# A change to a kernel

A Trainium2 kernel in Tile for eight cores. Each change is traced through the code before it is run; then its result is given, and at the end why.

## The inputs

From the reference program:

~~~python
D_MODEL = 1024
BATCH = 1
SEQ = 1024
DEPTH = 1
D_MIX = D_MODEL
HEAD_DIM = 128
GM_HEADS = 4
GM_WIDTH = GM_HEADS * HEAD_DIM
GM_CHUNK = 128
DN_HEADS = 4
DN_DK = 128
DN_DV = 128
DN_KEY = DN_HEADS * DN_DK
DN_VAL = DN_HEADS * DN_DV
DN_CHUNK = 64
CONV_W = 4
D_IN = 2 * GM_WIDTH + 2 * DN_KEY + 2 * DN_VAL + 2 * DN_HEADS
N_EXPERTS = 32
TOP_K = 4
D_FF = D_MODEL
SWIGLU_LIMIT = 7.0
SWIGLU_ALPHA = 1.702
MOE_BLOCK = 128
EPS = 1e-6
kernel_name = "hymba_gmlp_gdn_moe_layer"
_drawn_inputs = setup_float32
def setup_float32(seed: int = 0) -> dict:
    key = jax.random.key(0)
    ks = jax.random.split(key, 20)
    f32 = jnp.float32
    nrm = lambda k, shape, scale: jax.random.normal(k, shape, f32) * scale
    gain = lambda k, shape: 1.0 + 0.02 * jax.random.normal(k, shape, f32)
    dt = jnp.exp(jax.random.uniform(ks[8], (DEPTH, DN_HEADS), f32, np.log(1e-3), np.log(1e-1)))
    return {
        "x": nrm(ks[0], (BATCH, SEQ, D_MODEL), 1.0),
        "norm_mix_g": gain(ks[1], (DEPTH, D_MODEL)),
        "w_in": nrm(ks[2], (DEPTH, D_MODEL, D_IN), D_MODEL ** -0.5),
        "gm_norm_g": gain(ks[3], (DEPTH, GM_HEADS, HEAD_DIM)),
        "gm_ws": nrm(ks[4], (DEPTH, GM_HEADS, GM_CHUNK, GM_CHUNK), GM_CHUNK ** -0.5),
        "gm_bs": gain(ks[5], (DEPTH, GM_HEADS, GM_CHUNK)),
        "dn_conv_w": nrm(ks[6], (DEPTH, CONV_W, 3 * DN_KEY), CONV_W ** -0.5),
        "dn_a_log": jnp.log(jax.random.uniform(ks[7], (DEPTH, DN_HEADS), f32, 1.0, 16.0)),
        "dn_dt_bias": dt + jnp.log(-jnp.expm1(-dt)),
        "dn_norm_g": gain(ks[9], (DEPTH, DN_DV)),
        "w_out": nrm(ks[10], (DEPTH, D_MIX, D_MODEL), D_MIX ** -0.5),
        "norm_ffn_g": gain(ks[11], (DEPTH, D_MODEL)),
        "router_w": nrm(ks[12], (DEPTH, D_MODEL, N_EXPERTS), D_MODEL ** -0.5),
        "router_b": nrm(ks[13], (DEPTH, N_EXPERTS), 0.01),
        "exp_w_gu": nrm(ks[14], (DEPTH, N_EXPERTS, D_MODEL, 2 * D_FF), D_MODEL ** -0.5),
        "exp_b_gu": nrm(ks[15], (DEPTH, N_EXPERTS, 2 * D_FF), 0.01),
        "exp_w_down": nrm(ks[16], (DEPTH, N_EXPERTS, D_FF, D_MODEL), D_FF ** -0.5),
        "exp_b_down": nrm(ks[17], (DEPTH, N_EXPERTS, D_MODEL), 0.01),
        "final_norm_g": gain(ks[18], (D_MODEL,)),
    }
def setup_float32(seed=0):
    import zlib
    import numpy as np
    out = dict(_drawn_inputs(seed))
    spreads = {}
    factors = {'gm_norm_g': 2.924, 'exp_b_gu': 8.0, 'exp_b_down': 8.0, 'final_norm_g': 2.9}
    for name, (base, spread) in spreads.items():
        noise = np.random.default_rng([zlib.crc32(name.encode()), seed]).standard_normal(out[name].shape)
        drawn = base * np.exp(spread * noise) if base else spread * noise
        out[name] = __import__('jax').numpy.asarray(drawn.astype(out[name].dtype))
    for name, factor in factors.items():
        out[name] = (out[name] * factor).astype(out[name].dtype)
    return out
def setup_inputs():
    return {k: jnp.asarray(v).astype(jnp.bfloat16) for k, v in setup_float32(0).items()}
~~~

## The kernel

This version passes the check below. Parts that the changes do not touch are left out, as marked.

~~~python
import concourse.bass as bass
from concourse import mybir
from concourse.libnrt import PhysicalAddress, get_dma_mask_from_physical, logical_to_physical_core_id
F32 = mybir.dt.float32
BF = mybir.dt.bfloat16
U32 = mybir.dt.uint32
I32 = mybir.dt.int32
AF = mybir.ActivationFunctionType
OP = mybir.AluOpType
PSUM = bass.MemoryType.PSUM
GROUPS = [list(range(8))]
EPS = 1e-6
W = 256
NJ = W // 128
NEARLY = 5
NLATER = 3
TRASH = 1024
def input_shard_spec():
    ax = ("core_a", "core_b", "hbm")
    return {
        "exp_w_gu": (None, ax, None, None),
        "exp_b_gu": (None, ax, None),
        "exp_w_down": (None, ax, None, None),
    }
def kernel(tc, ins, outs):
    nc = tc.nc
    out = outs[0]
    V, A, G, T, S = nc.vector, nc.scalar, nc.gpsimd, nc.tensor, nc.sync
    pid = nc.partition_id()
    head = pid // 2
    half = pid % 2
    chunk = half * 4 + head
    hn_all = nc.dram_tensor("hn_all", [1024, 1024], BF)
    partial = [nc.dram_tensor(f"partial{n}", [1024 + 128, 512], BF) for n in range(2)]
    const_cm = tc.tile_pool(name="const", bufs=1)
    const = const_cm.__enter__()
    wpool_cm = tc.tile_pool(name="wexp", bufs=5)
    wpool = wpool_cm.__enter__()
    ps_cm = tc.tile_pool(name="ps", bufs=8, space=PSUM)
    psp = ps_cm.__enter__()
    def ps(shape, dt=F32):
        return psp.tile(shape, dt, name="psb", tag="psb")
    def cst(shape, dt, name):
        return const.tile(shape, dt, name=name, tag=name)
    tables = {"switch": None, "used": []}
    def nosync(first, then):
        tc.add_manual_dep(then.ins, first.ins.name,
                          mybir.DependencyInfo(mybir.DependencyClass.NoSync, mybir.DependencyReason.DATA),
                          reason="activation table")
    def table(name):
        sw = A.preload_act_table_set(name)
        for u in tables["used"]:
            nosync(u, sw)
        if tables["switch"] is not None:
            nosync(tables["switch"], sw)
        tables["switch"], tables["used"] = sw, []
    def act_fn(*args, **kw):
        r_ = A.activation(*args, **kw)
        nosync(tables["switch"], r_)
        tables["used"].append(r_)
        return r_
    def rsqrt(out_, in_, scale):
        p = out_.shape[0]
        act_fn(out_, in_, AF.Ln, bias=epsc[0:p, :], scale=scale)
        act_fn(out_, out_, AF.Exp, scale=-0.5)
    x = ins["x"]
    w3 = ins["w_in"][0].rearrange("(k p) c -> p k c", p=128)
    S1 = tc.tile_pool(name="s1", bufs=1)
    cur = [S1.__enter__()]
    def sb(shape, dt, name, tag=None):
        return cur[0].tile(shape, dt, name=name, tag=tag or name)
# ... lines 72 to 86 left out
    SE = tc.tile_pool(name="se", bufs=1, side="right")
# ... lines 88 to 91 left out
    rows = sb([32, 128], BF, "rows")
# ... lines 93 to 136 left out
    wexp = [[None] * 3 for _ in range(4)]
    def expert_part(n):
        e, i = n // 3, n % 3
        if i < 2:
            return ins["exp_w_gu"][0, e].rearrange("(k p) c -> p k c", p=128)[:, :, i * 1024:(i + 1) * 1024]
        return ins["exp_w_down"][0, e].rearrange("(k p) c -> p k c", p=128)
    def load_expert_part(n, pool, after=None):
        wtile = pool.tile([128, 8, 1024], BF, name="wexp", tag="wexp")
        if after is not None:
            G.tensor_copy(wtile[:, 0:8:4, 0:1], after)
        for k in range(0, 8, 4):
            S.dma_start(wtile[:, k:k + 4, :], expert_part(n)[:, k:k + 4, :])
        wexp[n // 3][n % 3] = wtile
# ... lines 150 to 156 left out
    id_bf = cst([128, 128], BF, "id_bf")
    G.affine_select(out=id_bf[:], in_=ones_bf[:], pattern=[[-1, 128]], compare_op=OP.is_equal,
                    fill=0.0, base=0, channel_multiplier=1)
# ... lines 160 to 165 left out
    G.affine_select(out=tri[:], in_=ones_f[:], pattern=[[1, 128]], compare_op=OP.is_ge, fill=0.0,
                    base=0, channel_multiplier=-1)
    G.affine_select(out=gtx[:], in_=ones_f[:], pattern=[[-1, 128]], compare_op=OP.is_ge, fill=0.0,
                    base=-1, channel_multiplier=1)
# ... lines 170 to 191 left out
        pt = ps([128, 4, 128], BF)
# ... lines 193 to 210 left out
        G.affine_select(out=v_, in_=v_, pattern=[[-2 * s_, nb], [0, 2 * s_]], compare_op=OP.is_ge, fill=0.0,
                        base=-s_, channel_multiplier=1)
        G.affine_select(out=v_, in_=v_, pattern=[[2 * s_, nb], [0, 2 * s_]], compare_op=OP.is_ge, fill=0.0,
                        base=2 * s_ - 1, channel_multiplier=-1)
        G.affine_select(out=v_, in_=v_, pattern=[[0, nb], [-1, 2 * s_]], compare_op=OP.is_ge, fill=0.0,
                        base=s_ - 1, channel_multiplier=0)
# ... lines 217 to 220 left out
    table("gelu_and_others")
    def project(i):
        pa = ps([128, 260])
        pb = ps([128, 256])
        for k in range(8):
            T.matmul(pa[:, 0:259], lhsT=wqkv[:, k, i, :], rhs=xT[:, k, 0:259], start=(k == 0), stop=(k == 7))
            T.matmul(pb[:], lhsT=wqkv[:, k, i, :], rhs=xT[:, k, 259:515], start=(k == 0), stop=(k == 7))
        A.activation(pre[:, i, 0:259], pa[:, 0:259], AF.Copy)
        V.tensor_copy(pre[:, i, 259:515], pb[:])
    def convolve(i):
        pc = ps([128, 512])
        for j in range(4):
            T.matmul(pc[:], lhsT=dg[:, i, j, :], rhs=pre[:, i, j:j + 512], start=(j == 0), stop=(j == 3))
        act_fn(th[:, i, :], pc[:], AF.Tanh)
        V.scalar_tensor_tensor(act[:, i, :], th[:, i, :], 1.0, pc[:], OP.add, OP.mult)
    zs = sb([128, 4, 128], F32, "zs")
    zt = sb([128, 4, 128], F32, "zt")
    def project_z(c):
        pz = ps([128, 130])
        for k in range(8):
            T.matmul(pz[:], lhsT=xT[:, k, 3 + c * 128:131 + c * 128], rhs=wz[:, k, :], start=(k == 0), stop=(k == 7))
        act_fn(zt[:, c, :], pz[:, 0:128], AF.Tanh, scale=0.5)
        V.scalar_tensor_tensor(zs[:, c, :], zt[:, c, :], 1.0, pz[:, 0:128], OP.add, OP.mult)
        V.tensor_copy(ab[:, c, :], pz[:, 128:130])
# ... lines 245 to 275 left out
    V.tensor_reduce(out=gss[:], in_=gsq[:].rearrange("p (h c) -> p h c", c=128), op=OP.add, axis=mybir.AxisListType.X)
# ... lines 277 to 286 left out
    V.tensor_tensor(wsT[:], pw[:], tri[:].unsqueeze(1).to_broadcast([128, 4, 128]), OP.mult)
    def gmlp_tail():
        pg = ps([128, 4, 128])
        for h in range(4):
            T.matmul(pg[:, h, :], lhsT=wsT[:, h, :], rhs=vn[:, h * 128:(h + 1) * 128], start=True, stop=True)
        mixa = sb([128, 4, 128], BF, "mixa")
        for h in range(4):
            V.scalar_tensor_tensor(mixa[:, h, :], pg[:, h, :], bs[:, h:h + 1], gu_[:, h * 128:(h + 1) * 128], OP.add, OP.mult)
        pm = ps([128, 4, 128], BF)
        for h in range(4):
            T.transpose(pm[:, h, :], mixa[:, h, :], id_bf[:])
        A.activation(mixT[:, 0:4, :], pm[:], AF.Copy)
# ... lines 299 to 302 left out
    bgu = cst([128, 64], F32, "bgu")
# ... lines 304 to 307 left out
    wpool2_cm = tc.tile_pool(name="wexp2", bufs=NLATER, reuse_waits="tile", side="right")
    wpool2 = wpool2_cm.__enter__()
    SG = tc.tile_pool(name="sg", bufs=1, reuse_waits="tile", side="right")
# ... lines 311 to 375 left out
    LT = sb([128, 4, 128], BF, "LT")
# ... lines 377 to 392 left out
    DD = [[sb([128, 2, 2, 128], BF, f"DD{g2}{i}") for i in range(2)] for g2 in range(2)]
# ... lines 394 to 422 left out
    Q = sb([128, 4, 128], BF, "Q")
    MT = sb([128, 4, 128], BF, "MT")
# ... lines 425 to 441 left out
    with tc.collective(replica_groups=GROUPS, shared_outs=[st_all[:]], sems=1) as cc:
        (recv,) = cc.sems
        inc = cc.remote_dma_broadcast_einops(st_all[:], st[:, 4, :], remote_sem=recv, repeat="R p f -> S p R f")
        cc.wait_inc(recv, inc, acquire=[st_all[:]])
    R = sb([128, 4, 128], BF, "R", "LT")
    po = ps([128, 4, 128])
# ... lines 448 to 474 left out
    with tc.collective(replica_groups=GROUPS, shared_outs=[rcv[:]], sems=1) as cc:
        (recv,) = cc.sems
        inc = cc.remote_dma_broadcast_einops(rcv[:], snd[:].rearrange("p c a f -> p (c a) f"), remote_sem=recv,
                                             rearrange="R p S f -> S p R f")
        cc.wait_inc(recv, inc, acquire=[rcv[:]])
    ph1 = [ps([128, 512]) for _ in range(2)]
    for n in range(2):
        for k in range(4):
            T.matmul(ph1[n][:], lhsT=mixT[:, k, :], rhs=wout[:, k, n * 512:(n + 1) * 512], start=(k == 0), stop=False)
    mixb = sb([128, 4, 128], BF, "mixb", "kb")
    V.tensor_copy(mixb[:].unsqueeze(2), rcv[:].rearrange("p (h a) f -> p h a f", a=2)[:, :, bass.ds(half, 1), :])
    zero = sb([128, 4, 128], BF, "zero", "wu")
    G.tensor_scalar(zero[:], mixb[:], 0.0, None, OP.mult)
    for n in range(2):
        S.dma_start(partial[n][:, :].rearrange("(c p) f -> p c f", p=128),
                    zero[:].rearrange("p h f -> p (h f)").unsqueeze(1).to_broadcast([128, 9, 512]))
    pm2 = ps([128, 4, 128], BF)
    for h in range(4):
        T.transpose(pm2[:, h, :], mixb[:, h, :], id_bf[:])
    V.tensor_copy(mixT[:, 4:8, :], pm2[:])
    h1 = cst([128, 1024], F32, "h1")
# ... lines 496 to 503 left out
        ns = slice(n * 512, (n + 1) * 512)
# ... lines 505 to 520 left out
    V.max(out=m8[:], in_=lg[:])
# ... lines 522 to 525 left out
    V.match_replace(out=rest[:], in_to_replace=m8[:], in_values=lg[:], imm_value=-3.0e38)
# ... lines 527 to 537 left out
    with tc.collective(replica_groups=GROUPS, shared_outs=[hn_all[:, :], g_all[:]], sems=2) as cc:
        r1, r2 = cc.sems
        i2 = cc.remote_dma_broadcast_einops(g_all[:], gate[:], remote_sem=r2, repeat="R p f -> S p R f")
        i1 = cc.remote_dma_broadcast_einops(hn_all[:, :], hn[:], remote_sem=r1, repeat="R p f -> S (R p) f")
        cc.wait_inc(r2, i2, acquire=[g_all[:]])
        cc.wait_inc(r1, i1, acquire=[hn_all[:, :]])
    pgt = ps([32, 128])
    T.transpose(pgt[:], gate[:], id_f[:])
    gT = cst([32, 128], BF, "gT")
    A.activation(gT[:], pgt[:], AF.Copy)
    SG.__exit__(None, None, None)
    S1.__exit__(None, None, None)
    def further_rounds():
        F1 = tc.tile_pool(name="over", bufs=1)
        fp = F1.__enter__()
        F2 = tc.tile_pool(name="over2", bufs=3)
        fq = F2.__enter__()
        def fb(shape, dt, name):
            return fp.tile(shape, dt, name="o_" + name, tag=name)
        V.tensor_scalar(nrf[:, 0, :], cnt[:], float(W), 1.0, OP.is_gt, OP.add)
        for r in range(2, 1024 // W):
            V.tensor_scalar(nrf[:, 1, :], cnt[:], float(W * r), None, OP.is_gt)
            V.tensor_tensor(nrf[:, 0, :], nrf[:, 0, :], nrf[:, 1, :], OP.add)
        V.tensor_copy(nri[:], nrf[:, 0, :])
        posc = fb([128, 8, 4], F32, "posc")
        V.tensor_copy(posc[:], posr[:])
        iox = fb([128, W], F32, "iox")
        G.iota(iox[:], pattern=[[1, W]], base=0, channel_multiplier=0, allow_small_or_imprecise_dtypes=True)
        r4 = fb([128, 8, 4, 4], BF, "r4")
        V.tensor_tensor(r4[:, :, :, 0], mk[:], pio[:].unsqueeze(2).to_broadcast([128, 8, 4]), OP.mult)
        V.tensor_tensor(r4[:, :, :, 1], mk[:], tio[:].unsqueeze(2).to_broadcast([128, 8, 4]), OP.mult)
        V.tensor_copy(r4[:, :, :, 2], mk[:])
        V.tensor_tensor(r4[:, :, :, 3], mk[:], gl[:], OP.mult)
        pe = fb([128, 8], F32, "pe")
        r4e = fb([128, 8, 4], BF, "r4e")
        be = fb([128, 16], F32, "be")
        Po = fb([128, 8, W], BF, "Po")
        slo = fb([128, NJ, 4], F32, "slo")
        ido = fb([128, 2, NJ], F32, "ido")
        idxo = fb([128, 2, NJ], I32, "idxo")
        tro = fb([128, NJ], F32, "tro")
        hgo = fb([128, NJ], F32, "hgo")
        XTo = fb([128, 8, W], BF, "XTo")
        HTo = fb([128, 8, W], BF, "HTo")
        yTo = fb([128, 8, W], BF, "yTo")
        go = fb([128, W], BF, "go")
        uo = fb([128, W], BF, "uo")
        so = fb([128, W], BF, "so")
        with tc.For_i(0, 4) as e:
            rounds = nc.values_load(nri[0:1, bass.ds(e, 1)], min_val=1, max_val=1024 // W)
            with tc.For_i(1, rounds) as _:
                V.tensor_scalar(posc[:, :, bass.ds(e, 1)], posc[:, :, bass.ds(e, 1)], -float(W), None, OP.add)
                V.tensor_copy(pe[:].unsqueeze(2), posc[:, :, bass.ds(e, 1)])
                V.tensor_copy(r4e[:].unsqueeze(2), r4[:, :, bass.ds(e, 1), :])
                V.tensor_copy(be[:], bgu[:, bass.ds(e * 16, 16)])
                pso = ps([128, NJ, 4])
                for t in range(8):
                    V.tensor_scalar(Po[:, t, :], iox[:], pe[:, t:t + 1], None, OP.is_equal)
                for j in range(NJ):
                    for t in range(8):
                        T.matmul(pso[:, j], lhsT=Po[:, t, j * 128:(j + 1) * 128], rhs=r4e[:, t, :], start=(t == 0), stop=(t == 7))
                V.tensor_copy(slo[:], pso[:])
                V.scalar_tensor_tensor(ido[:, 0, :], slo[:, :, 1], 128.0, slo[:, :, 0], OP.mult, OP.add)
                V.tensor_scalar(tro[:], slo[:, :, 2], -1.0, 1.0, OP.mult, OP.add)
                V.scalar_tensor_tensor(ido[:, 1, :], tro[:], pio_t[:], ido[:, 0, :], OP.mult, OP.add)
                V.tensor_copy(idxo[:], ido[:])
                V.tensor_scalar(hgo[:], slo[:, :, 3], 1.0 / 1.702, None, OP.mult)
                for j in range(NJ):
                    xg = fq.tile([128, 1024], BF, name="o_xg", tag="xg")
                    G.indirect_dma_start(out=xg[:], out_offset=None, in_=hn_all[:, :],
                                         in_offset=bass.IndirectOffsetOnAxis(ap=idxo[:, 0, j:j + 1].bitcast(U32), axis=0))
                    px = ps([128, 8, 128], BF)
                    for k in range(8):
                        T.transpose(px[:, k, :], xg[:, k * 128:(k + 1) * 128], id_bf[:])
                    V.tensor_copy(XTo[:, :, j * 128:(j + 1) * 128], px[:])
                for m in range(8):
                    pgu = ps([128, 2, W])
                    for i in range(2):
                        wt = fq.tile([128, 8, 1, 128], BF, name="o_wt", tag="wt")
                        S.dma_start(wt[:], ins["exp_w_gu"][0].rearrange("e (k p) c -> p k e c", p=128)[:, :, bass.ds(e, 1), i * 1024 + m * 128:i * 1024 + (m + 1) * 128])
                        for k in range(8):
                            T.matmul(pgu[:, i, :], lhsT=wt[:, k, 0, :], rhs=XTo[:, k, :], start=(k == 0), stop=(k == 7))
                    V.tensor_scalar(go[:], pgu[:, 0, :], be[:, m:m + 1], 7.0, OP.add, OP.min)
                    V.tensor_scalar(uo[:], pgu[:, 1, :], be[:, 8 + m:9 + m], 8.0, OP.add, OP.min)
                    act_fn(so[:], go[:], AF.Silu, scale=1.702)
                    V.scalar_tensor_tensor(HTo[:, m, :], uo[:], -6.0, so[:], OP.max, OP.mult)
                for m in range(8):
                    wt = fq.tile([128, 8, 1, 128], BF, name="o_wt", tag="wt")
                    S.dma_start(wt[:], ins["exp_w_down"][0].rearrange("e (k p) c -> p k e c", p=128)[:, :, bass.ds(e, 1), m * 128:(m + 1) * 128])
                    py = ps([128, W])
                    for k in range(8):
                        T.matmul(py[:], lhsT=wt[:, k, 0, :], rhs=HTo[:, k, :], start=(k == 0), stop=(k == 7))
                    A.activation(yTo[:, m, :], py[:], AF.Copy)
                for n in range(2):
                    for j in range(NJ):
                        pt = ps([128, 4, 128], BF)
                        for k in range(4):
                            T.transpose(pt[:, k, :], yTo[:, 4 * n + k, j * 128:(j + 1) * 128], id_bf[:])
                        yo = fq.tile([128, 512], BF, name="o_y", tag="y")
                        V.tensor_scalar(yo[:], pt[:].rearrange("p k f -> p (k f)"), hgo[:, j:j + 1], None, OP.mult)
                        G.indirect_dma_start(out=partial[n][:, :], out_offset=bass.IndirectOffsetOnAxis(ap=idxo[:, 1, j:j + 1].bitcast(U32), axis=0),
                                             in_=yo[:], in_offset=None, compute_op=OP.add)
        F2.__exit__(None, None, None)
        F1.__exit__(None, None, None)
    M0 = tc.tile_pool(name="route", bufs=1, reuse_waits="tile")
    mcur = [M0.__enter__()]
    def mb(shape, dt, name):
        return mcur[0].tile(shape, dt, name=name, tag=name)
    gl = mb([128, 8, 4], F32, "gl")
    V.tensor_copy(gl[:], g_all[:, :, bass.ds(pid * 4, 4)])
    iow = mb([128, 128], F32, "iow")
    G.iota(iow[:], pattern=[[1, 128]], base=0, channel_multiplier=0, allow_small_or_imprecise_dtypes=True)
    iow_b = mb([128, 128], BF, "iow_b")
    G.tensor_copy(iow_b[:], iow[:])
    pio = mb([128, 1], F32, "pio")
    G.iota(pio[:], pattern=[[0, 1]], base=0, channel_multiplier=1, allow_small_or_imprecise_dtypes=True)
    pio_t = mb([128, 1], F32, "pio_t")
    G.tensor_scalar(pio_t[:], pio[:], float(TRASH), None, OP.add)
    tio = mb([128, 8], F32, "tio")
    G.iota(tio[:], pattern=[[1, 8]], base=0, channel_multiplier=0, allow_small_or_imprecise_dtypes=True)
    ustr = mb([128, 128], BF, "ustr")
    G.affine_select(out=ustr[:], in_=ones_bf[:], pattern=[[1, 128]], compare_op=OP.is_ge, fill=0.0,
                    base=-1, channel_multiplier=-1)
    mk = mb([128, 8, 4], BF, "mk")
# ... lines 662 to 664 left out
    for t in range(7):
        T.matmul(ppos[:, t + 1:8, :], lhsT=ones_bf[:], rhs=mk[:, t:t + 1, :].to_broadcast([128, 7 - t, 4]),
                 start=False, stop=(t == 6))
    pcnt = ps([128, 4])
    for t in range(8):
        T.matmul(pcnt[:], lhsT=ones_bf[:], rhs=mk[:, t, :], start=(t == 0), stop=(t == 7))
    cn = mb([128, 4], F32, "cn")
    cni = mb([128, 4], I32, "cni")
    V.tensor_scalar(cn[:], pcnt[:], float(W), 1.0, OP.min, OP.max)
    V.tensor_copy(cni[:], cn[:])
    nj1 = mb([128, 8, 4], F32, "nj1")
    pos = mb([128, 8, 4], F32, "pos")
    V.tensor_scalar(nj1[:], ppos[:], 128.0, None, OP.is_ge)
    V.scalar_tensor_tensor(pos[:], nj1[:], -128.0, ppos[:], OP.mult, OP.add)
    RR = mb([128, 8, 4, NJ, 4], BF, "RR")
    rsel = mb([128, 8, 4, NJ], F32, "rsel")
    G.tensor_tensor(rsel[:, :, :, 1], nj1[:], mk[:], OP.mult)
    G.tensor_tensor(rsel[:, :, :, 0], mk[:], rsel[:, :, :, 1], OP.subtract)
    for j in range(NJ):
        G.tensor_tensor(RR[:, :, :, j, 0], rsel[:, :, :, j], pio[:].unsqueeze(2).to_broadcast([128, 8, 4]), OP.mult)
        G.tensor_tensor(RR[:, :, :, j, 1], rsel[:, :, :, j], tio[:].unsqueeze(2).to_broadcast([128, 8, 4]), OP.mult)
        G.tensor_copy(RR[:, :, :, j, 2], rsel[:, :, :, j])
        G.tensor_tensor(RR[:, :, :, j, 3], rsel[:, :, :, j], gl[:], OP.mult)
    nrf = mb([128, 4, 4], F32, "nrf")
    nri = mb([128, 4], I32, "nri")
    over = mb([128, 1], F32, "over")
    overi = mb([128, 1], I32, "overi")
    posr = mb([128, 8, 4], F32, "posr")
    cnt = mb([128, 4], F32, "cnt")
    V.tensor_copy(posr[:], ppos[:])
    V.tensor_copy(cnt[:], pcnt[:])
    V.tensor_reduce(out=over[:], in_=cnt[:], op=OP.max, axis=mybir.AxisListType.X)
    V.tensor_copy(overi[:], over[:])
    table("silu_and_others")
    most = nc.values_load(overi[0:1, 0:1], min_val=0, max_val=1024)
    with tc.If(most > W):
        further_rounds()
    M1 = tc.tile_pool(name="moe", bufs=1, reuse_waits="tile")
    mp = M1.__enter__()
    mcur[0] = mp
    M2 = tc.tile_pool(name="moe2", bufs=2, reuse_waits="tile")
    mp2 = M2.__enter__()
    P = mb([128, 8, 4, 128], BF, "P")
    sl = mb([128, 4, NJ, 4], F32, "sl")
    idf = mb([128, 4, NJ, 2], F32, "idf")
    idx = mb([128, 4, NJ, 2], I32, "idx")
    hg = mb([128, 4, NJ], F32, "hg")
    tr = mb([128, 4, NJ], F32, "tr")
    psl = ps([128, 4, NJ, 4])
    def route(e):
        for t in range(8):
            V.tensor_scalar(P[:, t, e, :], iow_b[:], pos[:, t, e:e + 1], None, OP.is_equal)
            T.matmul(psl[:, e], lhsT=P[:, t, e, :], rhs=RR[:, t, e], start=(t == 0), stop=(t == 7))
        V.tensor_copy(sl[:, e], psl[:, e])
        V.scalar_tensor_tensor(idf[:, e, :, 0], sl[:, e, :, 1], 128.0, sl[:, e, :, 0], OP.mult, OP.add)
        V.tensor_scalar(tr[:, e], sl[:, e, :, 2], -1.0, 1.0, OP.mult, OP.add)
        V.scalar_tensor_tensor(idf[:, e, :, 1], tr[:, e], pio_t[:], idf[:, e, :, 0], OP.mult, OP.add)
        V.tensor_copy(idx[:, e], idf[:, e])
        V.tensor_scalar(hg[:, e], sl[:, e, :, 3], 1.0 / 1.702, None, OP.mult)
    sh = lambda eng, ap, i: ap.shape_from_register(eng.shape_register(i))
    gb_ = [mb([128, W], BF, f"g_{i}") for i in range(3)]
    ub_ = [mb([128, W], BF, f"u_{i}") for i in range(3)]
    sb_ = [mb([128, W], BF, f"s_{i}") for i in range(3)]
    yT = mb([128, 8, W], BF, "yT")
    for i in range(3):
        for t_ in (gb_[i], ub_[i], sb_[i]):
            G.memset(t_[:], 0.0)
    G.memset(yT[:], 0.0)
    Xg, XT, HT = {}, {}, {}
    def gather(e):
        for j in range(NJ):
            Xg[e, j] = mp2.tile([128, 1024], BF, name="Xg", tag="Xg", bufs=4)
            G.indirect_dma_start(out=Xg[e, j][:], out_offset=None, in_=hn_all[:, :],
                                 in_offset=bass.IndirectOffsetOnAxis(ap=idx[:, e, j, 0:1].bitcast(U32), axis=0))
    def turn_in(e):
        XT[e] = mp2.tile([128, 8, W], BF, name="XT", tag="XT")
        for j in range(NJ):
            px = ps([128, 8, 128], BF)
            for k in range(8):
                T.transpose(px[:, k, :], Xg[e, j][:, k * 128:(k + 1) * 128], id_bf[:])
            V.tensor_copy(XT[e][:, 0:4, j * 128:(j + 1) * 128], px[:, 0:4, :])
            A.activation(XT[e][:, 4:8, j * 128:(j + 1) * 128], px[:, 4:8, :], AF.Copy)
    def gate_up(e, m):
        if m == 0:
# ... lines 749 to 751 left out
            HT[e] = mp2.tile([128, 8, W], BF, name="HT", tag="HT")
        pgu = ps([128, 2, W])
# ... lines 754 to 762 left out
        if m:
            product(e, m - 1)
    def product(e, m):
        V.tensor_tensor(HT[e][:, m, :], ub_[m % 3][:], sb_[m % 3][:], OP.mult)
    def down(e, m):
        py = ps([128, W])
        for k in range(8):
            T.matmul(sh(T, py[:], e), lhsT=wexp[e][2][:, k, m * 128:(m + 1) * 128], rhs=sh(T, HT[e][:, k, :], e),
                     start=(k == 0), stop=(k == 7))
        A.activation(sh(A, yT[:, m, :], e), sh(A, py[:], e), AF.Copy)
    def turn_out(e, n):
        for j in range(NJ):
            pt = ps([128, 4, 128], BF)
            for k in range(4):
                T.transpose(pt[:, k, :], yT[:, 4 * n + k, j * 128:(j + 1) * 128], id_bf[:])
            ysb = mp2.tile([128, 512], BF, name="ysb", tag="ysb", bufs=4)
            V.tensor_scalar(ysb[:], pt[:].rearrange("p k f -> p (k f)"), hg[:, e, j:j + 1], None, OP.mult)
            G.indirect_dma_start(out=partial[n][:, :], out_offset=bass.IndirectOffsetOnAxis(ap=idx[:, e, j, 1:2].bitcast(U32), axis=0),
                                 in_=ysb[:], in_offset=None, compute_op=OP.add)
    route(0)
    gather(0)
    route(1)
    gather(1)
    turn_in(0)
    for e in range(4):
# ... lines 788 to 804 left out
        if e == 3:
            pieces = wpool.tile([128, 2, 8, 512], BF, name="pieces", tag="wexp")
            done = tc.collective(replica_groups=GROUPS, shared_outs=[pieces[:]], sems=2)
            cc = done.__enter__()
        for m in range(8):
            down(e, m)
            if e == 3 and m in (5, 7):
                n = m // 7
                turn_out(e, n)
                inc = cc.remote_dma_broadcast_einops(pieces[:, n], partial[n][0:1024, :], remote_sem=cc.sems[n],
                                                     rearrange="R (S p) f -> S p R f")
                cc.wait_inc(cc.sems[n], inc, acquire=[pieces[:, n]])
    done.__exit__(None, None, None)
    f_all = wpool.tile([128, 8, 1024], BF, name="wexp", tag="wexp")
    V.memset(f_all[:], 0.0)
    h2 = mb([128, 1024], F32, "h2")
    h2g = mb([128, 1024], F32, "h2g")
    fs2 = mb([128, 2], F32, "fs2")
    fss = mb([128, 1], F32, "fss")
    fsq = mb([128, 2, 512], F32, "fsq")
    fo = mb([128, 1024], BF, "fo")
    table("natural_log_exp_and_others")
    for n in range(2):
        ns = slice(n * 512, (n + 1) * 512)
        pf = ps([128, 512])
        T.matmul(pf[:], lhsT=gT[:], rhs=bds[:, ns], start=True, stop=False)
        for r in range(8):
            T.matmul(pf[:], lhsT=id_bf[:], rhs=pieces[:, n, r, :], start=False, stop=(r == 7))
        V.tensor_tensor(h2[:, ns], h1[:, ns], pf[:], OP.add)
        A.activation(fsq[:, n, :], h2[:, ns], AF.Square, accum_out=fs2[:, n:n + 1])
        V.tensor_tensor(h2g[:, ns], h2[:, ns], fing[:, ns], OP.mult)
    V.tensor_tensor(fss[:], fs2[:, 0:1], fs2[:, 1:2], OP.add)
    rsqrt(fss[:], fss[:], 1.0 / 1024)
    V.tensor_scalar(fo[:, 0:512], h2g[:, 0:512], fss[:], None, OP.mult)
    A.activation(fo[:, 512:1024], h2g[:, 512:1024], AF.Copy, scale=fss[:])
    with tc.collective(replica_groups=GROUPS, shared_outs=[f_all[:]], sems=1) as cc:
        (recv,) = cc.sems
        for arm in tc.SwitchCoreId([mybir.EngineType.Pool]):
            rank = arm.logical % 8
            phys = [logical_to_physical_core_id(arm.logical - rank + r, arm.node_id_4, trn_type="TRN2") for r in range(8)]
            to = PhysicalAddress.from_phys(phys[0], node_id=arm.node_id_4)
            mask = get_dma_mask_from_physical(arm.pa.phys, phys[0])
            cc.remote_dma(f_all[:, rank, :], fo[:], remote_sem=recv, pid=to.pnc, routing_id=to.rid, dma_engine_mask=mask)
            if rank == 0:
                inc = sum(bin(get_dma_mask_from_physical(p, phys[0])).count("1") for p in phys)
                cc.wait_inc(recv, inc, acquire=[f_all[:]])
    for a in range(2):
        for h in range(4):
            S.dma_start(out[0, (a * 4 + h) * 128:(a * 4 + h + 1) * 128, :], f_all[:, 2 * h + a, :])
    M2.__exit__(None, None, None)
    M1.__exit__(None, None, None)
    M0.__exit__(None, None, None)
    wpool2_cm.__exit__(None, None, None)
    ps_cm.__exit__(None, None, None)
    wpool_cm.__exit__(None, None, None)
    const_cm.__exit__(None, None, None)
~~~

## The check

Each version is built for the chip and then run in the instruction-level simulator with its race detector on. The run must end, and the outputs must be finite and agree with the reference within bounds. A version can fail by a data race, a semaphore race, a deadlock, NaN or inf, wrong values, a read of memory that it has not written, or a refusal by the build. The simulator fills memory that was never written with NaN and refuses most reads of bytes that still belong to an earlier tile. Tile gives a tile its slot at its first write; tiles of one tag take their slots in the order in which the code first writes them, while other ready work may be reordered; a deadlock over slots is found when the kernel is built.

## Change 1, to the kernel above

~~~diff
--- before.py
+++ after.py
@@ -31,7 +31,7 @@
     half = pid % 2
     chunk = half * 4 + head
     hn_all = nc.dram_tensor("hn_all", [1024, 1024], BF)
-    partial = [nc.dram_tensor(f"partial{n}", [1024 + 128, 512], BF) for n in range(2)]
+    partial = [nc.dram_tensor(f"partial{n}", [1024 + 256, 512], BF) for n in range(2)]
     const_cm = tc.tile_pool(name="const", bufs=1)
     const = const_cm.__enter__()
     wpool_cm = tc.tile_pool(name="wexp", bufs=5)
@@ -487,7 +487,7 @@
     G.tensor_scalar(zero[:], mixb[:], 0.0, None, OP.mult)
     for n in range(2):
         S.dma_start(partial[n][:, :].rearrange("(c p) f -> p c f", p=128),
-                    zero[:].rearrange("p h f -> p (h f)").unsqueeze(1).to_broadcast([128, 9, 512]))
+                    zero[:].rearrange("p h f -> p (h f)").unsqueeze(1).to_broadcast([128, 10, 512]))
     pm2 = ps([128, 4, 128], BF)
     for h in range(4):
         T.transpose(pm2[:, h, :], mixb[:, h, :], id_bf[:])
@@ -547,98 +547,6 @@
     A.activation(gT[:], pgt[:], AF.Copy)
     SG.__exit__(None, None, None)
     S1.__exit__(None, None, None)
-    def further_rounds():
-        F1 = tc.tile_pool(name="over", bufs=1)
-        fp = F1.__enter__()
-        F2 = tc.tile_pool(name="over2", bufs=3)
-        fq = F2.__enter__()
-        def fb(shape, dt, name):
-            return fp.tile(shape, dt, name="o_" + name, tag=name)
-        V.tensor_scalar(nrf[:, 0, :], cnt[:], float(W), 1.0, OP.is_gt, OP.add)
-        for r in range(2, 1024 // W):
-            V.tensor_scalar(nrf[:, 1, :], cnt[:], float(W * r), None, OP.is_gt)
-            V.tensor_tensor(nrf[:, 0, :], nrf[:, 0, :], nrf[:, 1, :], OP.add)
-        V.tensor_copy(nri[:], nrf[:, 0, :])
-        posc = fb([128, 8, 4], F32, "posc")
-        V.tensor_copy(posc[:], posr[:])
-        iox = fb([128, W], F32, "iox")
-        G.iota(iox[:], pattern=[[1, W]], base=0, channel_multiplier=0, allow_small_or_imprecise_dtypes=True)
-        r4 = fb([128, 8, 4, 4], BF, "r4")
-        V.tensor_tensor(r4[:, :, :, 0], mk[:], pio[:].unsqueeze(2).to_broadcast([128, 8, 4]), OP.mult)
-        V.tensor_tensor(r4[:, :, :, 1], mk[:], tio[:].unsqueeze(2).to_broadcast([128, 8, 4]), OP.mult)
-        V.tensor_copy(r4[:, :, :, 2], mk[:])
-        V.tensor_tensor(r4[:, :, :, 3], mk[:], gl[:], OP.mult)
-        pe = fb([128, 8], F32, "pe")
-        r4e = fb([128, 8, 4], BF, "r4e")
-        be = fb([128, 16], F32, "be")
-        Po = fb([128, 8, W], BF, "Po")
-        slo = fb([128, NJ, 4], F32, "slo")
-        ido = fb([128, 2, NJ], F32, "ido")
-        idxo = fb([128, 2, NJ], I32, "idxo")
-        tro = fb([128, NJ], F32, "tro")
-        hgo = fb([128, NJ], F32, "hgo")
-        XTo = fb([128, 8, W], BF, "XTo")
-        HTo = fb([128, 8, W], BF, "HTo")
-        yTo = fb([128, 8, W], BF, "yTo")
-        go = fb([128, W], BF, "go")
-        uo = fb([128, W], BF, "uo")
-        so = fb([128, W], BF, "so")
-        with tc.For_i(0, 4) as e:
-            rounds = nc.values_load(nri[0:1, bass.ds(e, 1)], min_val=1, max_val=1024 // W)
-            with tc.For_i(1, rounds) as _:
-                V.tensor_scalar(posc[:, :, bass.ds(e, 1)], posc[:, :, bass.ds(e, 1)], -float(W), None, OP.add)
-                V.tensor_copy(pe[:].unsqueeze(2), posc[:, :, bass.ds(e, 1)])
-                V.tensor_copy(r4e[:].unsqueeze(2), r4[:, :, bass.ds(e, 1), :])
-                V.tensor_copy(be[:], bgu[:, bass.ds(e * 16, 16)])
-                pso = ps([128, NJ, 4])
-                for t in range(8):
-                    V.tensor_scalar(Po[:, t, :], iox[:], pe[:, t:t + 1], None, OP.is_equal)
-                for j in range(NJ):
-                    for t in range(8):
-                        T.matmul(pso[:, j], lhsT=Po[:, t, j * 128:(j + 1) * 128], rhs=r4e[:, t, :], start=(t == 0), stop=(t == 7))
-                V.tensor_copy(slo[:], pso[:])
-                V.scalar_tensor_tensor(ido[:, 0, :], slo[:, :, 1], 128.0, slo[:, :, 0], OP.mult, OP.add)
-                V.tensor_scalar(tro[:], slo[:, :, 2], -1.0, 1.0, OP.mult, OP.add)
-                V.scalar_tensor_tensor(ido[:, 1, :], tro[:], pio_t[:], ido[:, 0, :], OP.mult, OP.add)
-                V.tensor_copy(idxo[:], ido[:])
-                V.tensor_scalar(hgo[:], slo[:, :, 3], 1.0 / 1.702, None, OP.mult)
-                for j in range(NJ):
-                    xg = fq.tile([128, 1024], BF, name="o_xg", tag="xg")
-                    G.indirect_dma_start(out=xg[:], out_offset=None, in_=hn_all[:, :],
-                                         in_offset=bass.IndirectOffsetOnAxis(ap=idxo[:, 0, j:j + 1].bitcast(U32), axis=0))
-                    px = ps([128, 8, 128], BF)
-                    for k in range(8):
-                        T.transpose(px[:, k, :], xg[:, k * 128:(k + 1) * 128], id_bf[:])
-                    V.tensor_copy(XTo[:, :, j * 128:(j + 1) * 128], px[:])
-                for m in range(8):
-                    pgu = ps([128, 2, W])
-                    for i in range(2):
-                        wt = fq.tile([128, 8, 1, 128], BF, name="o_wt", tag="wt")
-                        S.dma_start(wt[:], ins["exp_w_gu"][0].rearrange("e (k p) c -> p k e c", p=128)[:, :, bass.ds(e, 1), i * 1024 + m * 128:i * 1024 + (m + 1) * 128])
-                        for k in range(8):
-                            T.matmul(pgu[:, i, :], lhsT=wt[:, k, 0, :], rhs=XTo[:, k, :], start=(k == 0), stop=(k == 7))
-                    V.tensor_scalar(go[:], pgu[:, 0, :], be[:, m:m + 1], 7.0, OP.add, OP.min)
-                    V.tensor_scalar(uo[:], pgu[:, 1, :], be[:, 8 + m:9 + m], 8.0, OP.add, OP.min)
-                    act_fn(so[:], go[:], AF.Silu, scale=1.702)
-                    V.scalar_tensor_tensor(HTo[:, m, :], uo[:], -6.0, so[:], OP.max, OP.mult)
-                for m in range(8):
-                    wt = fq.tile([128, 8, 1, 128], BF, name="o_wt", tag="wt")
-                    S.dma_start(wt[:], ins["exp_w_down"][0].rearrange("e (k p) c -> p k e c", p=128)[:, :, bass.ds(e, 1), m * 128:(m + 1) * 128])
-                    py = ps([128, W])
-                    for k in range(8):
-                        T.matmul(py[:], lhsT=wt[:, k, 0, :], rhs=HTo[:, k, :], start=(k == 0), stop=(k == 7))
-                    A.activation(yTo[:, m, :], py[:], AF.Copy)
-                for n in range(2):
-                    for j in range(NJ):
-                        pt = ps([128, 4, 128], BF)
-                        for k in range(4):
-                            T.transpose(pt[:, k, :], yTo[:, 4 * n + k, j * 128:(j + 1) * 128], id_bf[:])
-                        yo = fq.tile([128, 512], BF, name="o_y", tag="y")
-                        V.tensor_scalar(yo[:], pt[:].rearrange("p k f -> p (k f)"), hgo[:, j:j + 1], None, OP.mult)
-                        G.indirect_dma_start(out=partial[n][:, :], out_offset=bass.IndirectOffsetOnAxis(ap=idxo[:, 1, j:j + 1].bitcast(U32), axis=0),
-                                             in_=yo[:], in_offset=None, compute_op=OP.add)
-        F2.__exit__(None, None, None)
-        F1.__exit__(None, None, None)
     M0 = tc.tile_pool(name="route", bufs=1, reuse_waits="tile")
     mcur = [M0.__enter__()]
     def mb(shape, dt, name):
@@ -651,8 +559,9 @@
     G.tensor_copy(iow_b[:], iow[:])
     pio = mb([128, 1], F32, "pio")
     G.iota(pio[:], pattern=[[0, 1]], base=0, channel_multiplier=1, allow_small_or_imprecise_dtypes=True)
-    pio_t = mb([128, 1], F32, "pio_t")
-    G.tensor_scalar(pio_t[:], pio[:], float(TRASH), None, OP.add)
+    pio_t = mb([128, NJ], F32, "pio_t")
+    for j in range(NJ):
+        G.tensor_scalar(pio_t[:, j:j + 1], pio[:], float(TRASH + 128 * j), None, OP.add)
     tio = mb([128, 8], F32, "tio")
     G.iota(tio[:], pattern=[[1, 8]], base=0, channel_multiplier=0, allow_small_or_imprecise_dtypes=True)
     ustr = mb([128, 128], BF, "ustr")
@@ -668,10 +577,6 @@
     pcnt = ps([128, 4])
     for t in range(8):
         T.matmul(pcnt[:], lhsT=ones_bf[:], rhs=mk[:, t, :], start=(t == 0), stop=(t == 7))
-    cn = mb([128, 4], F32, "cn")
-    cni = mb([128, 4], I32, "cni")
-    V.tensor_scalar(cn[:], pcnt[:], float(W), 1.0, OP.min, OP.max)
-    V.tensor_copy(cni[:], cn[:])
     nj1 = mb([128, 8, 4], F32, "nj1")
     pos = mb([128, 8, 4], F32, "pos")
     V.tensor_scalar(nj1[:], ppos[:], 128.0, None, OP.is_ge)
@@ -685,20 +590,10 @@
         G.tensor_tensor(RR[:, :, :, j, 1], rsel[:, :, :, j], tio[:].unsqueeze(2).to_broadcast([128, 8, 4]), OP.mult)
         G.tensor_copy(RR[:, :, :, j, 2], rsel[:, :, :, j])
         G.tensor_tensor(RR[:, :, :, j, 3], rsel[:, :, :, j], gl[:], OP.mult)
-    nrf = mb([128, 4, 4], F32, "nrf")
-    nri = mb([128, 4], I32, "nri")
-    over = mb([128, 1], F32, "over")
-    overi = mb([128, 1], I32, "overi")
+    cnt = mb([128, 4], F32, "cnt")
+    V.tensor_copy(cnt[:], pcnt[:])
     posr = mb([128, 8, 4], F32, "posr")
-    cnt = mb([128, 4], F32, "cnt")
     V.tensor_copy(posr[:], ppos[:])
-    V.tensor_copy(cnt[:], pcnt[:])
-    V.tensor_reduce(out=over[:], in_=cnt[:], op=OP.max, axis=mybir.AxisListType.X)
-    V.tensor_copy(overi[:], over[:])
-    table("silu_and_others")
-    most = nc.values_load(overi[0:1, 0:1], min_val=0, max_val=1024)
-    with tc.If(most > W):
-        further_rounds()
     M1 = tc.tile_pool(name="moe", bufs=1, reuse_waits="tile")
     mp = M1.__enter__()
     mcur[0] = mp
@@ -718,9 +613,10 @@
         V.tensor_copy(sl[:, e], psl[:, e])
         V.scalar_tensor_tensor(idf[:, e, :, 0], sl[:, e, :, 1], 128.0, sl[:, e, :, 0], OP.mult, OP.add)
         V.tensor_scalar(tr[:, e], sl[:, e, :, 2], -1.0, 1.0, OP.mult, OP.add)
-        V.scalar_tensor_tensor(idf[:, e, :, 1], tr[:, e], pio_t[:], idf[:, e, :, 0], OP.mult, OP.add)
+        V.tensor_tensor(tr[:, e], tr[:, e], pio_t[:], OP.mult)
+        V.tensor_tensor(idf[:, e, :, 1], tr[:, e], idf[:, e, :, 0], OP.add)
         V.tensor_copy(idx[:, e], idf[:, e])
-        V.tensor_scalar(hg[:, e], sl[:, e, :, 3], 1.0 / 1.702, None, OP.mult)
+        return V.tensor_scalar(hg[:, e], sl[:, e, :, 3], 1.0 / 1.702, None, OP.mult)
     sh = lambda eng, ap, i: ap.shape_from_register(eng.shape_register(i))
     gb_ = [mb([128, W], BF, f"g_{i}") for i in range(3)]
     ub_ = [mb([128, W], BF, f"u_{i}") for i in range(3)]
@@ -730,6 +626,7 @@
         for t_ in (gb_[i], ub_[i], sb_[i]):
             G.memset(t_[:], 0.0)
     G.memset(yT[:], 0.0)
+    table("silu_and_others")
     Xg, XT, HT = {}, {}, {}
     def gather(e):
         for j in range(NJ):
@@ -777,12 +674,112 @@
                 T.transpose(pt[:, k, :], yT[:, 4 * n + k, j * 128:(j + 1) * 128], id_bf[:])
             ysb = mp2.tile([128, 512], BF, name="ysb", tag="ysb", bufs=4)
             V.tensor_scalar(ysb[:], pt[:].rearrange("p k f -> p (k f)"), hg[:, e, j:j + 1], None, OP.mult)
-            G.indirect_dma_start(out=partial[n][:, :], out_offset=bass.IndirectOffsetOnAxis(ap=idx[:, e, j, 1:2].bitcast(U32), axis=0),
-                                 in_=ysb[:], in_offset=None, compute_op=OP.add)
+            sc_ = G.indirect_dma_start(out=partial[n][:, :], out_offset=bass.IndirectOffsetOnAxis(ap=idx[:, e, j, 1:2].bitcast(U32), axis=0),
+                                       in_=ysb[:], in_offset=None, compute_op=OP.add)
+            if j:
+                tc.declare_no_dep(sc_.ins, first.ins, reason="distinct rows")
+            first = sc_
+    def further_rounds():
+        F1 = tc.tile_pool(name="over", bufs=1)
+        fp = F1.__enter__()
+        F2 = tc.tile_pool(name="over2", bufs=2)
+        fq = F2.__enter__()
+        def fb(shape, dt, name):
+            return fp.tile(shape, dt, name="o_" + name, tag=name)
+        nrf = fb([128, 2, 4], F32, "nrf")
+        nri = fb([128, 4], I32, "nri")
+        V.tensor_scalar(nrf[:, 0, :], cnt[:], float(W), 1.0, OP.is_gt, OP.add)
+        for r in range(2, 1024 // W):
+            V.tensor_scalar(nrf[:, 1, :], cnt[:], float(W * r), None, OP.is_gt)
+            V.tensor_tensor(nrf[:, 0, :], nrf[:, 0, :], nrf[:, 1, :], OP.add)
+        V.tensor_copy(nri[:], nrf[:, 0, :])
+        r4 = fb([128, 8, 4, 4], BF, "r4")
+        V.tensor_tensor(r4[:, :, :, 0], mk[:], pio[:].unsqueeze(2).to_broadcast([128, 8, 4]), OP.mult)
+        V.tensor_tensor(r4[:, :, :, 1], mk[:], tio[:].unsqueeze(2).to_broadcast([128, 8, 4]), OP.mult)
+        V.tensor_copy(r4[:, :, :, 2], mk[:])
+        V.tensor_tensor(r4[:, :, :, 3], mk[:], gl[:], OP.mult)
+        pe = fb([128, NJ, 8], F32, "pe")
+        r4e = fb([128, 8, 4], BF, "r4e")
+        be = fb([128, 16], F32, "be")
+        slo = fb([128, NJ, 4], F32, "slo")
+        ido = fb([128, 2, NJ], F32, "ido")
+        idxo = fb([128, 2, NJ], I32, "idxo")
+        tro = fb([128, NJ], F32, "tro")
+        hgo = fb([128, NJ], F32, "hgo")
+        XTo = mp2.tile([128, 8, 256], BF, name="XT", tag="XT")
+        HTo = mp2.tile([128, 8, 256], BF, name="HT", tag="HT")
+        go, uo, so = gb_[0], ub_[0], sb_[0]
+        with tc.For_i(0, 4) as e:
+            rounds = nc.values_load(nri[0:1, bass.ds(e, 1)], min_val=1, max_val=1024 // W)
+            with tc.For_i(1, rounds) as _:
+                V.tensor_scalar(posr[:, :, bass.ds(e, 1)], posr[:, :, bass.ds(e, 1)], -float(W), None, OP.add)
+                for j in range(NJ):
+                    V.tensor_scalar(pe[:, j, :].unsqueeze(2), posr[:, :, bass.ds(e, 1)], -128.0 * j, None, OP.add)
+                V.tensor_copy(r4e[:].unsqueeze(2), r4[:, :, bass.ds(e, 1), :])
+                V.tensor_copy(be[:], bgu[:, bass.ds(e * 16, 16)])
+                for j in range(NJ):
+                    pso = ps([128, 4])
+                    for t in range(8):
+                        V.tensor_scalar(P[:, t, 2 + j, :], iow_b[:], pe[:, j, t:t + 1], None, OP.is_equal)
+                        T.matmul(pso[:], lhsT=P[:, t, 2 + j, :], rhs=r4e[:, t, :], start=(t == 0), stop=(t == 7))
+                    V.tensor_copy(slo[:, j, :], pso[:])
+                V.scalar_tensor_tensor(ido[:, 0, :], slo[:, :, 1], 128.0, slo[:, :, 0], OP.mult, OP.add)
+                V.tensor_scalar(tro[:], slo[:, :, 2], -1.0, 1.0, OP.mult, OP.add)
+                V.tensor_tensor(tro[:], tro[:], pio_t[:, 0:NJ], OP.mult)
+                V.tensor_tensor(ido[:, 1, :], tro[:], ido[:, 0, :], OP.add)
+                V.tensor_copy(idxo[:], ido[:])
+                V.tensor_scalar(hgo[:], slo[:, :, 3], 1.0 / 1.702, None, OP.mult)
+                for j in range(NJ):
+                    xg = fq.tile([128, 1024], BF, name="o_xg", tag="xg")
+                    G.indirect_dma_start(out=xg[:], out_offset=None, in_=hn_all[:, :],
+                                         in_offset=bass.IndirectOffsetOnAxis(ap=idxo[:, 0, j:j + 1].bitcast(U32), axis=0))
+                    px = ps([128, 8, 128], BF)
+                    for k in range(8):
+                        T.transpose(px[:, k, :], xg[:, k * 128:(k + 1) * 128], id_bf[:])
+                    V.tensor_copy(XTo[:, :, j * 128:(j + 1) * 128], px[:])
+                with tc.For_i(0, 8) as m:
+                    pgu = ps([128, 2, W])
+                    for i in range(2):
+                        wt = fq.tile([128, 8, 1, 128], BF, name="o_wt", tag="wt")
+                        S.dma_start(wt[:], ins["exp_w_gu"][0].rearrange("e (k p) c -> p k e c", p=128)[:, :, bass.ds(e, 1), bass.ds(m * 128 + i * 1024, 128)])
+                        for k in range(8):
+                            T.matmul(pgu[:, i, :], lhsT=wt[:, k, 0, :], rhs=XTo[:, k, 0:W], start=(k == 0), stop=(k == 7))
+                    V.tensor_scalar(go[:, 0:W], pgu[:, 0, :], be[:, bass.ds(m, 1)], 7.0, OP.add, OP.min)
+                    V.tensor_scalar(uo[:, 0:W], pgu[:, 1, :], be[:, bass.ds(m + 8, 1)], 8.0, OP.add, OP.min)
+                    act_fn(so[:, 0:W], go[:, 0:W], AF.Silu, scale=1.702)
+                    V.scalar_tensor_tensor(HTo[:, bass.ds(m, 1), 0:W].rearrange("p a f -> p (a f)"), uo[:, 0:W], -6.0, so[:, 0:W], OP.max, OP.mult)
+                with tc.For_i(0, 8) as m:
+                    wt = fq.tile([128, 8, 1, 128], BF, name="o_wt", tag="wt")
+                    S.dma_start(wt[:], ins["exp_w_down"][0].rearrange("e (k p) c -> p k e c", p=128)[:, :, bass.ds(e, 1), bass.ds(m * 128, 128)])
+                    py = ps([128, W])
+                    for k in range(8):
+                        T.matmul(py[:], lhsT=wt[:, k, 0, :], rhs=HTo[:, k, 0:W], start=(k == 0), stop=(k == 7))
+                    A.activation(yT[:, bass.ds(m, 1), 0:W].rearrange("p a f -> p (a f)"), py[:], AF.Copy)
+                for n in range(2):
+                    for j in range(NJ):
+                        pt = ps([128, 4, 128], BF)
+                        for k in range(4):
+                            T.transpose(pt[:, k, :], yT[:, 4 * n + k, j * 128:(j + 1) * 128], id_bf[:])
+                        yo = fq.tile([128, 512], BF, name="o_y", tag="y")
+                        V.tensor_scalar(yo[:], pt[:].rearrange("p k f -> p (k f)"), hgo[:, j:j + 1], None, OP.mult)
+                        G.indirect_dma_start(out=partial[n][:, :], out_offset=bass.IndirectOffsetOnAxis(ap=idxo[:, 1, j:j + 1].bitcast(U32), axis=0),
+                                             in_=yo[:], in_offset=None, compute_op=OP.add)
+        F2.__exit__(None, None, None)
+        F1.__exit__(None, None, None)
     route(0)
     gather(0)
-    route(1)
+    last = route(1)
     gather(1)
+    over = mb([128, 1], F32, "over")
+    overi = mb([128, 1], I32, "overi")
+    V.tensor_reduce(out=over[:], in_=cnt[:], op=OP.max, axis=mybir.AxisListType.X)
+    nosync(last, V.tensor_copy(overi[:], over[:]))
+    most = nc.values_load(overi[0:1, 0:1], min_val=0, max_val=1024)
+    with tc.If(most > W):
+        further_rounds()
+    cni = mb([128, 4], I32, "cni")
+    V.tensor_scalar(cnt[:], cnt[:], float(W), 1.0, OP.min, OP.max)
+    V.tensor_copy(cni[:], cnt[:])
     turn_in(0)
     for e in range(4):
         for m in range(8):
@@ -817,11 +814,11 @@
     done.__exit__(None, None, None)
     f_all = wpool.tile([128, 8, 1024], BF, name="wexp", tag="wexp")
     V.memset(f_all[:], 0.0)
-    h2 = mb([128, 1024], F32, "h2")
-    h2g = mb([128, 1024], F32, "h2g")
+    fin = wpool.tile([128, 4096], F32, name="fin", tag="wexp")
+    h2, h2g, fsq = fin[:, 0:1024], fin[:, 1024:2048], fin[:, 2048:3072].rearrange("p (n f) -> p n f", n=2)
     fs2 = mb([128, 2], F32, "fs2")
+    fbias = mb([128, 1], F32, "fbias")
     fss = mb([128, 1], F32, "fss")
-    fsq = mb([128, 2, 512], F32, "fsq")
     fo = mb([128, 1024], BF, "fo")
     table("natural_log_exp_and_others")
     for n in range(2):
@@ -833,24 +830,32 @@
         V.tensor_tensor(h2[:, ns], h1[:, ns], pf[:], OP.add)
         A.activation(fsq[:, n, :], h2[:, ns], AF.Square, accum_out=fs2[:, n:n + 1])
         V.tensor_tensor(h2g[:, ns], h2[:, ns], fing[:, ns], OP.mult)
-    V.tensor_tensor(fss[:], fs2[:, 0:1], fs2[:, 1:2], OP.add)
-    rsqrt(fss[:], fss[:], 1.0 / 1024)
-    V.tensor_scalar(fo[:, 0:512], h2g[:, 0:512], fss[:], None, OP.mult)
-    A.activation(fo[:, 512:1024], h2g[:, 512:1024], AF.Copy, scale=fss[:])
-    with tc.collective(replica_groups=GROUPS, shared_outs=[f_all[:]], sems=1) as cc:
-        (recv,) = cc.sems
+        if n == 0:
+            V.tensor_scalar(fbias[:], fs2[:, 0:1], 1.0 / 1024, EPS, OP.mult, OP.add)
+    act_fn(fss[:], fs2[:, 1:2], AF.Ln, bias=fbias[:], scale=1.0 / 1024)
+    act_fn(fss[:], fss[:], AF.Exp, scale=-0.5)
+    for n in range(2):
+        o = n * 512
+        V.tensor_scalar(fo[:, o:o + 256], h2g[:, o:o + 256], fss[:], None, OP.mult)
+        A.activation(fo[:, o + 256:o + 512], h2g[:, o + 256:o + 512], AF.Copy, scale=fss[:])
+    with tc.collective(replica_groups=GROUPS, shared_outs=[f_all[:]], sems=2) as cc:
         for arm in tc.SwitchCoreId([mybir.EngineType.Pool]):
             rank = arm.logical % 8
             phys = [logical_to_physical_core_id(arm.logical - rank + r, arm.node_id_4, trn_type="TRN2") for r in range(8)]
             to = PhysicalAddress.from_phys(phys[0], node_id=arm.node_id_4)
             mask = get_dma_mask_from_physical(arm.pa.phys, phys[0])
-            cc.remote_dma(f_all[:, rank, :], fo[:], remote_sem=recv, pid=to.pnc, routing_id=to.rid, dma_engine_mask=mask)
+            for n in range(2):
+                ns = slice(n * 512, (n + 1) * 512)
+                cc.remote_dma(f_all[:, rank, ns], fo[:, ns], remote_sem=cc.sems[n], pid=to.pnc, routing_id=to.rid, dma_engine_mask=mask)
             if rank == 0:
                 inc = sum(bin(get_dma_mask_from_physical(p, phys[0])).count("1") for p in phys)
-                cc.wait_inc(recv, inc, acquire=[f_all[:]])
-    for a in range(2):
-        for h in range(4):
-            S.dma_start(out[0, (a * 4 + h) * 128:(a * 4 + h + 1) * 128, :], f_all[:, 2 * h + a, :])
+                for n in range(2):
+                    cc.wait_inc(cc.sems[n], inc, acquire=[f_all[:, :, n * 512:(n + 1) * 512]])
+    for n in range(2):
+        ns = slice(n * 512, (n + 1) * 512)
+        for a in range(2):
+            S.dma_start(out[0, a * 512:(a + 1) * 512, ns].rearrange("(h p) f -> p h f", p=128),
+                        f_all[:].rearrange("p (h a) f -> p h a f", a=2)[:, :, a, ns])
     M2.__exit__(None, None, None)
     M1.__exit__(None, None, None)
     M0.__exit__(None, None, None)
~~~

### Trace

1. Hunks in order.
 - `partial` grows to 1280 rows, and its zero fill to 10 blocks.
 - `further_rounds` leaves its old place; `cn`, early `cni`, `nrf`, `nri`, `posc` and the early `If` go.
 - `pio_t` becomes [128, 2]. `cnt` and `posr` stay in M0.
 - `route` uses two tensor_tensor ops and returns its last instruction. `table("silu_and_others")` moves after the memsets.
 - `turn_out` adds `declare_no_dep` between its two scatters.
 - `further_rounds` returns after M1/M2 open, borrowing tags XT and HT, `P[:, t, 2 + j]`, `gb_[0]`, `ub_[0]`, `sb_[0]` and `yT`. The `If` follows `gather(1)`, then comes `cni`.
 - The tail puts `h2`, `h2g`, `fsq` in a wexp-tagged `fin`, reshapes the rsqrt, splits the last send over two semaphores, and stores in four DMAs.

2. Zero fill: "(c p) f -> p c f" with p=128 gives c = 1280/128 = 10, and the broadcast is [128, 10, 512]. They agree, so every row that a scatter accumulates into starts at zero. The pieces send still takes `partial[n][0:1024, :]`, so trash rows are never sent.

3. Can two scatters hit one row? `pio_t[:, j]` = 1024 + 128j + p: j=0 covers 1024 to 1151, j=1 covers 1152 to 1279, the last row of 1280. For a used slot, tr = 0 and the index is 128·t + p. For an empty one, sl is all zero, tr = 1, and the index is the trash row. All are exact in fp32. Slots 0 to 127 take tokens with ppos below 128 and slots 128 to 255 the next; one expert's tokens have distinct positions, so j=0 and j=1 name disjoint rows. With ppos at or above 256, pos is at least 128 and matches nothing in `iow_b`.

4. That matters because `tc.declare_no_dep(sc_.ins, first.ins, ...)` removes the order. The Trainium skill's DMA page warns that an accumulating DMA beside another access of the same bytes loses an update, and that duplicate indices inside one DMA lose all but one. Step 3 gives distinct rows in each DMA and across the pair. `first` is set at j=0 before j=1 reads it. Expert e+1 may share tokens with expert e, so its scatter has to follow both of e's; the declaration names only the pair (sc_, first), and those later pairs are left alone. How the builder keeps the earlier writer of the pair on its list is not shown; this remains a modest risk.

5. `route` operands: `tr[:, e]` is [128, 2], `pio_t[:]` is [128, 2], `idf[:, e, :, 1]` is [128, 2]; all are SBUF and all start at partition 0, so VectorE's two-input quadrant rule holds. `psl[:, e]` groups run one after another in one bank; the start of group 1 clears bits and not data, so group 0's sums stay readable.

6. Names and moves. Does anything read `cni` before it exists? It is now written after the `If`, before `turn_in(0)` and before any `gate_up`. Its uses lie in left-out lines of `gate_up`, whose calls come later. Its value min(max) of `cnt` equals the old one from `pcnt`. The in-place clamp of `cnt` follows the reads by `over` and `nrf` in code order, so a tracked write-after-read orders it. `overi` gets the added edge from `last`; `last` depends on route(1) only, not on `overi`, so no cycle forms.

7. The conditional body. Is every borrowed tile safe later?
 - `P[:, t, 2 + j]` uses columns 2 and 3, and route(2) and route(3) rewrite them before reading.
 - `posr` is decremented in place, while `route` reads `pos`, a separate tile.
 - `gb_[0]`, `ub_[0]`, `sb_[0]` and `yT` were zeroed and would hold finite values afterwards; empty slots are multiplied by hg = 0.
 - XT has two slots: XTo, XT[0], then XT[1] on XTo's slot once the block has ended. HT goes the same way. XTo's readers all lie in the block, so nothing waits on a later tile.

8. Arithmetic in the body, expert with 300 tokens: `nrf` = 2, so one trip of `For_i(1, 2)`. posr 256 becomes 0, and j=0 matches it at slot 0; posr 299 becomes 43. With j=1, pe = 43 − 128 is negative and matches nothing. `pso` is [128, 4], one tile per j, with start at t=0 and stop at t=7. Weight columns run m·128 + 1024·i, at m=7, i=1 giving 1920 to 2047 of 2048. `be` columns are m and m+8, up to 15. `HTo[:, ds(m,1), 0:W]` rearranges to [128, 256]. All in bounds. Runtime-offset scalars and the two runtime offsets in the weight DMA are new forms; `r4[:, :, bass.ds(e, 1), :]` and the former weight DMA already take runtime slices, and no printed line forbids the second offset.

9. How often is that body run? 1024·4/32 = 128 tokens per expert on average; exceeding 256 looks unlikely with these drawn weights, but the build must still accept it.

10. Space. The over pools now coexist with M1. F2 takes 2·(2048 + 2048 + 1024) = 10240 bytes. F1, padded to 32: nrf 32, nri 32, r4 256, pe 64, r4e 64, be 64, slo 32, ido 32, idxo 32, tro 32, hgo 32, in all 672. Sum 10912. M1 loses h2, h2g and fsq, 12288 bytes, and gains four small tiles (over, overi, cni, fbias), 128. So the peak is 1248 below the M1 peak that fitted before, and M0 shrinks besides.

11. `fin` is 4096·4 = 16384 bytes, equal to a wexp tile of 8·1024·2. Five slots serve pieces, f_all and fin at the end; the slots that they need are freed by the gate, up and down matmuls, none of which waits on fin. h2 occupies 0 to 1023, h2g 1024 to 2047, fsq 2048 to 3071; each is written before read, and the unused last 1024 columns are never read.

12. Tail numbers: fbias = s0/1024 + EPS, then Ln(s1/1024 + fbias), then Exp(−0.5·): the same rsqrt. `fbias` is a [128, 1] fp32 SBUF tile, legal as a ScalarE bias; it reads column 0 of fs2 while ScalarE writes column 1. The four `fo` pieces cover 0-255, 256-511, 512-767, 768-1023.

13. Last send: each core issues two remote DMAs, halves `ns`, one on each of sems[0] and sems[1]. The expected `inc` is the mask bit count over eight senders; each semaphore gets one DMA per sender, so each total equals inc, and neither wait can be met by the other half. The acquires cover f_all[:, :, 0:512] and 512:1024. Stores: row a·512 + h·128 + p from f_all[p, 2h + a], identical to the old rows.

14. Table move: the Silu set is loaded after every use of the earlier set, and before the `If`. Any `act_fn` traced afterwards hangs on that switch, and the later `table("natural_log_exp_and_others")` on all of those uses.

15. Weighing: no certain fault appears. The riskiest new access is the unordered pair of accumulating scatters, closed by `float(TRASH + 128 * j)` with distinct tokens per slot. Remaining doubts are the builder's handling of that declaration and of runtime offsets in the nested loops. A pass is expected.

Verdict before the run: it passes the check (chance of passing: 77 in 100).

### Result

The version deadlocked.

~~~text
concourse.bass_interp.DeadlockException: Deadlock detected!
Tile wexp_1786 (needed by I-1787, InstDMACopy from kernel.py::148) is waiting for a slot of tag 'wexp' (without tag= or offset=, a tile's tag is its name) of pool 'wexp' (bufs=5); all of that tag's slots are held by wexp_181, wexp_184, wexp_187, wexp_190, wexp_193.
Tile psb_1324 (needed by I-1251, BassTileConditionalBlock from kernel.py::778) is waiting for a slot of tag 'psb' (without tag= or offset=, a tile's tag is its name) of pool 'ps' (bufs=8); only 1 of that tag's slots is held (by psb_1149), but this control-flow block can't start until as many are free as its body uses.
If the tiles on a line above must be live at the same time, raise bufs= for their tag or give some of them another tag.
Core 0, ins I-1498, InstTensorScalarPtr from kernel.py::781 deadlocked waiting for instruction I-1260, InstTensorScalarPtr from kernel.py::691 to complete in instruction I-1498
Core 0, ins I-1498, InstTensorScalarPtr from kernel.py::781 deadlocked waiting for instruction I-1263, InstTensorScalarPtr from kernel.py::693 to complete in instruction I-1498
Core 0, ins I-1498, InstTensorScalarPtr from kernel.py::781 deadlocked waiting for instruction I-1261, InstTensorScalarPtr from kernel.py::693 to complete in instruction I-1498
Core 0, ins I-1499, InstTensorCopy from kernel.py::782 deadlocked waiting for instruction I-1498, InstTensorScalarPtr from kernel.py::781 to complete in instruction I-1499
Core 0, ins I-1502, InstMatmult from kernel.py::641 deadlocked waiting for instruction I-1486, InstMatmult from kernel.py::762 to start in instruction I-1502
Core 0, ins I-1503, InstMatmult from kernel.py::641 deadlocked waiting for instruction I-1486, InstMatmult from kernel.py::762 to start in instruction I-1503
Core 0, ins I-1503, InstMatmult from kernel.py::641 deadlocked waiting for instruction I-1502, InstMatmult from kernel.py::641 to start in instruction I-1503
[cut]
~~~

## Trying a fix

The `psb_1324` line belongs to the conditional block at line 778, `with tc.If(most > W)`: it needs more free `psb` slots than the seven left while `psb_1149` holds one of eight. `psb_1149` is by elimination `psl`, first written by `route(0)` and used again by `route(2)` and `route(3)`, whose calls lie in left-out lines, likely in the expert loop. The body creates ten `psb` tiles per trip (2 `pso`, 2 `px`, `pgu`, `py`, 4 `pt`). Change 1 moved the block between `route(1)` and those calls, which rewrite columns of `P` that its body uses, so each side waits for the other. The `wexp_1786` line and the printed Core 0 lines look like consequences; the message is cut. One cure is to release `psl` before the block. A PSUM tile per `route` call does that without moving left-out calls.

~~~diff
--- before.py
+++ after.py
@@ -606,10 +606,10 @@
     hg = mb([128, 4, NJ], F32, "hg")
     tr = mb([128, 4, NJ], F32, "tr")
-    psl = ps([128, 4, NJ, 4])
     def route(e):
+        psl = ps([128, NJ, 4])
         for t in range(8):
             V.tensor_scalar(P[:, t, e, :], iow_b[:], pos[:, t, e:e + 1], None, OP.is_equal)
-            T.matmul(psl[:, e], lhsT=P[:, t, e, :], rhs=RR[:, t, e], start=(t == 0), stop=(t == 7))
-        V.tensor_copy(sl[:, e], psl[:, e])
+            T.matmul(psl[:], lhsT=P[:, t, e, :], rhs=RR[:, t, e], start=(t == 0), stop=(t == 7))
+        V.tensor_copy(sl[:, e], psl[:])
         V.scalar_tensor_tensor(idf[:, e, :, 0], sl[:, e, :, 1], 128.0, sl[:, e, :, 0], OP.mult, OP.add)
         V.tensor_scalar(tr[:, e], sl[:, e, :, 2], -1.0, 1.0, OP.mult, OP.add)
~~~

Each `psl` now ends at its copy into `sl`, so all eight `psb` slots can be free when the block starts. The matmul output keeps its shape [128, 2, 4], and each group opens with its own start. Later calls of `route` take a slot that depends only on earlier work. What remains is what the deadlock may have hidden: space for the pools inside the block, runtime offsets there, and the declared independence of the scatters. Chance of passing: 80 in 100.

The patched version passed the check.

The run confirms that a `psl` freed within each `route` call ends the deadlock; the patched version was not run on a chip. The patch cures the fault and takes back nothing of the change; later `route` calls now queue for a `psb` slot. That `route(2)` and `route(3)` come after the block follows from the printed code: only `route(0)` and `route(1)` stand before it, and `turn_out(e)` reads `idx[:, e]` for every expert. Their exact place is in left-out lines. "ten `psb` tiles per trip" should read ten traced: `pgu` and `py` stand in `tc.For_i(0, 8) as m`, eight passes each per trip. Nor is ten the number of slots needed: the block could not start with seven free and the patched version passes with a pool of eight, so its need is eight.

## Why change 1 failed

The rule comes from the message: a conditional block starts only when as many slots of a tag are free as its body uses, so a tile of that tag that is live on both sides of the block and that the body does not itself use counts against it throughout. Before the change the `If` stood ahead of the first write of `psl`, and `ppos` and `pcnt` had been copied out. `nosync(last, V.tensor_copy(overi[:], over[:]))` now puts the test after `route(1)`.

On a chip. The build stops while the instructions are being ordered, so no program exists and nothing reaches a chip.

The trace in hindsight. Step 7 asked "Is every borrowed tile safe later?" and went through `P`, `posr`, `XT`, `HT` and `yT`, all SBUF. It never asked which PSUM tiles are live across the moved `If`. Step 10 then totalled SBUF only, and step 8 saw "`pso` is [128, 4], one tile per j" without counting `psb`. Step 5 had `psl` in hand and looked at its bank bits, not its lifetime.

The text at hand showed the parts, though the rule for blocks is known only from the message: `psl` precedes `route`, the block follows `route(1)`, step 7 itself places `route(2)` and `route(3)` later, and the body makes ten `ps(...)` calls on a pool of 8.

Step 6's "no cycle forms" considered only the dependency edges of `overi`, not slots. Step 15's "no certain fault appears" and its ranking of the two scatters as riskiest were wrong for the same reason. The byte sums in steps 10 and 11 recount correctly. The doubts about `declare_no_dep` and about runtime offsets in the nested loops brought no failure in the check of the patched version, which leaves both alone.

To carry over. When an `If` or another control-flow block comes to stand between two uses of a tile, list the tiles of each tag the body uses that stay live across it, and check that the free slots still cover the body's need. A PSUM accumulator shared by calls on both sides of the block keeps a slot throughout when the later calls must follow the block, as `route(2)` and `route(3)` must here, since they rewrite columns of `P` that the body uses.
